# A change to a kernel

A Trainium2 kernel in Tile. Each change is traced through the code before it is run; then its result is given, and at the end why.

## The inputs

From the reference program:

~~~python
D_MODEL = 1024
BATCH = 1
SEQ = 256
DEPTH = 2
N_EVEN = (DEPTH + 1) // 2
N_ODD = DEPTH // 2
GROUP_WIDTH = D_MODEL // 2
RET_HEADS = 4
RET_HEAD_DIM = GROUP_WIDTH // RET_HEADS
RET_W = RET_HEADS * RET_HEAD_DIM
RET_THETA = 10000.0
DIFF_HEADS = 4
DIFF_HEAD_DIM = GROUP_WIDTH // (2 * DIFF_HEADS)
DIFF_V_DIM = 2 * DIFF_HEAD_DIM
DIFF_QK_W = 2 * DIFF_HEADS * DIFF_HEAD_DIM
DIFF_V_W = DIFF_HEADS * DIFF_V_DIM
ROPE_THETA = 500000.0
DIFF_ROT_DIM = DIFF_HEAD_DIM // 4
MLA_HEADS = 4
MLA_Q_RANK = 256
MLA_KV_RANK = 128
MLA_NOPE = 64
MLA_ROPE = 32
MLA_V = GROUP_WIDTH // MLA_HEADS
GLA_HEADS = 4
GLA_K_DIM = GROUP_WIDTH // 2 // GLA_HEADS
GLA_V_DIM = GROUP_WIDTH // GLA_HEADS
GLA_K_W = GLA_HEADS * GLA_K_DIM
GLA_V_W = GLA_HEADS * GLA_V_DIM
GLA_GATE_RANK = 16
GLA_TAU = 16.0
CHUNK = 64
Q_BLOCK = 128
N_GROUPS = 4
EXPERTS_PER_GROUP = 8
N_EXPERTS = N_GROUPS * EXPERTS_PER_GROUP
TOP_K_IN_GROUP = 2
D_EXPERT = 512
MOE_BLOCK = 128
ALPHA = (2.0 * DEPTH) ** 0.25
def setup_inputs(seed=0):
    out = dict(first_inputs(seed))
    for name, value in second_inputs(seed + 1).items():
        if name != "x":
            out[name + "_2"] = value
    return out
def setup_inputs(seed=0):
    import zlib
    import numpy as np
    out = dict(_drawn_inputs(seed))
    spreads = {}
    factors = {'ev_lk1': 4.819,
     'ev_lq2': 4.931,
     'ev_subln': 7.935,
     'od_q_norm': 8.0,
     'od_w_uq': 2.907,
     'od_kv_norm': 8.0,
     'od_gla_w2_f': 3.676,
     'od_gla_w2_b': 3.193,
     'od_gla_norm': 8.0,
     'moe_b_grp': 8.0,
     'moe_b_exp': 8.0,
     'norm1_g_2': 2.796,
     'b_gate_2': 8.0,
     'conv_b_2': 5.992,
     'd_skip_2': 30.979,
     'ssd_norm_g_2': 4.185,
     'q_norm_g_2': 8.0,
     'k_norm_g_2': 8.0,
     'sinks_2': 8.0}
    for name, (base, spread) in spreads.items():
        noise = np.random.default_rng([zlib.crc32(name.encode()), seed]).standard_normal(out[name].shape)
        drawn = base * np.exp(spread * noise) if base else spread * noise
        out[name] = jnp.asarray(drawn.astype(out[name].dtype))
    for name, factor in factors.items():
        out[name] = (out[name] * factor).astype(out[name].dtype)
    return out
~~~

## The kernel

This version passes the check below. Parts that the changes do not touch are left out, as marked.

~~~python
import math
import numpy as np
import concourse.bass as bass
import concourse.bacc as bacc
import concourse.tile as tile
from concourse import mybir
from concourse.bass import ds
F32 = mybir.dt.float32
F32R = mybir.dt.float32r
I32 = mybir.dt.int32
U8 = mybir.dt.uint8
AF = mybir.ActivationFunctionType
ALU = mybir.AluOpType
AX = mybir.AxisListType
PSUM = bass.MemoryType.PSUM
DRAM = bass.MemoryType.DRAM
P = 128
D = 1024
T = 256
ALPHA = 4.0 ** 0.25
LN_EPS = 1e-5
EPS = 1e-6
NH_F = 2048
NW = 4
NV = 4
NT2 = 3
NT4 = 2
NX = 4
NH = 9
# ... lines 30 to 36 left out
def const_tables():
# ... lines 38 to 40 left out
    def rope(dim, theta, n):
        inv = np.power(f(theta), -np.arange(0, dim, 2, dtype=f) / f(dim)).astype(f)
        ang = np.arange(n, dtype=f)[:, None] * inv[None, :]
        return np.cos(ang).astype(f).T, np.sin(ang).astype(f).T
# ... lines 45 to 50 left out
    a += [np.tile(cd, (2, 1)), np.tile(sd, (2, 1))]
# ... lines 52 to 68 left out
    c2, s2 = np.tile(np.concatenate([co, co], 0), (2, 1)), np.tile(np.concatenate([-si, si], 0), (2, 1))
# ... lines 70 to 77 left out
    kk = np.arange(P)[None, :]
# ... lines 79 to 97 left out
    for r in (np.arange(1, 65), np.arange(4, 0, -1), np.arange(8, 0, -1), np.arange(7), np.arange(32)):
        m.append(np.tile(r.astype(f), (P, 1)))
    c["cst_m"] = np.concatenate(m, 1).astype(f)
    return c
class K:
    def __init__(self, tc, A, es):
        self.tc, self.nc, self.A = tc, tc.nc, A
        self.base = es.enter_context(tc.tile_pool(name="base", bufs=1))
        self.ps = es.enter_context(tc.tile_pool(name="ps", bufs=1, space=PSUM))
        self.dr = es.enter_context(tc.tile_pool(name="dr", bufs=1, space=DRAM))
        self.big = None
        self.n = 0
        self.wring, self.wn = [], 0
        self.ident = self.base.tile([P, P], F32, name="ident", tag="ident", bufs=1)
        self.dma(self.ident, A["ident"])
        self.ones = self.base.tile([P, P], F32, name="ones", tag="ones", bufs=1)
        self.nc.gpsimd.memset(self.ones, 1.0)
    def set_ring(self, tags):
        self.wring, self.wn = tags, 0
    def wslot(self):
        tag, n, pool, f = self.wring[self.wn % len(self.wring)]
        self.wn += 1
        return pool.tile([P, f], F32, name=self.nm("w"), tag=tag, bufs=n)
    def nm(self, s):
        self.n += 1
        return f"{s}_{self.n}"
    def c_tile(self, shape, tag, dt=F32):
        return self.big.tile(shape, dt, name=self.nm(tag), tag="c_" + tag, bufs=1)
    def tl(self, shape, tag, bufs, dt=F32):
        return self.big.tile(shape, dt, name=self.nm(tag), tag=tag, bufs=bufs)
    def H(self, dt=F32):
        return self.big.tile([P, NH_F], dt, name=self.nm("H"), tag="H", bufs=NH)
    def scratch(self, first, n):
        self.sc, self.sc0, self.scn, self.sci = self.tl([P, 2048], "S", 1), first, n, 0
        return self.sc
    def t1(self):
        a = self.sc0 + 256 * (self.sci % self.scn)
        self.sci += 1
        return self.sc[:, a : a + 256]
    def pd(self, n=512):
        return self.ps.tile([P, 512], F32, name=self.nm("pd"), tag="pd", bufs=4)
    def pq(self, n=512):
        return self.ps.tile([P, 512], F32, name=self.nm("pq"), tag="pq", bufs=4)
    def dma(self, out, in_, eng=None):
        return (eng or self.nc.sync).dma_start(out, in_)
    def mm(self, out, l, r, start=True, stop=True, **kw):
        return self.nc.tensor.matmul(out, l, r, start=start, stop=stop, **kw)
    def tr(self, out, in_):
        return self.nc.tensor.transpose(out, in_, self.ident[: in_.shape[0], : in_.shape[0]])
    def act(self, out, in_, func, **kw):
        return self.nc.scalar.activation(out, in_, func, **kw)
    def acopy(self, out, in_):
        return self.nc.scalar.copy(out, in_)
    def tt(self, out, a, b, op):
        return self.nc.vector.tensor_tensor(out=out, in0=a, in1=b, op=op)
    def mul(self, out, a, b):
        return self.tt(out, a, b, ALU.mult)
    def add(self, out, a, b):
        return self.tt(out, a, b, ALU.add)
    def sub(self, out, a, b):
        return self.tt(out, a, b, ALU.subtract)
    def ts(self, out, a, s1, op0, s2=None, op1=None):
        if op1 is None:
            return self.nc.vector.tensor_scalar(out=out, in0=a, scalar1=s1, scalar2=None, op0=op0)
        return self.nc.vector.tensor_scalar(out=out, in0=a, scalar1=s1, scalar2=s2, op0=op0, op1=op1)
    def stt(self, out, a, s, b, op0, op1):
        return self.nc.vector.scalar_tensor_tensor(out=out, in0=a, scalar=s, in1=b, op0=op0, op1=op1)
    def red(self, out, a, op, axis=AX.X):
        return self.nc.vector.tensor_reduce(out=out, in_=a, axis=axis, op=op)
    def rsqrt(self, v, shape, tag="rsq", eps=0.0):
        i = self.tl(shape, tag + "_i", 1, I32)
        y = self.tl(shape, tag + "_y", 2)
        t = self.tl(shape, tag + "_t", 1)
        x = self.tl(shape, tag + "_h", 1)
        self.root(y, i, t, x, v, eps)
        return y
# ... lines 174 to 186 left out
    def hilo(self, hi, lo, src):
        self.acopy(hi, src)
        self.sub(lo, src, hi)
    def mm3(self, out, lh, ll, rh, rl, start, stop, **kw):
        self.mm(out, lh, rh, start=start, stop=False, **kw)
        self.mm(out, lh, rl, start=False, stop=False, **kw)
        self.mm(out, ll, rh, start=False, stop=stop, **kw)
    def wload(self, src, n, eng=None):
        kk = src.shape[1]
        v = self.wslot()[:, : kk * n].rearrange("p (k f) -> p k f", k=kk)
        self.dma(v, src, eng)
        return v
    def wsplit(self, v):
        kk, n = v.shape[1], v.shape[2]
        hi = self.big.tile([P, 2048], F32R, name=self.nm("Xh"), tag="X", bufs=NX)
        lo = self.big.tile([P, 2048], F32R, name=self.nm("Xl"), tag="X", bufs=NX)
        h = hi[:, : kk * n].rearrange("p (k f) -> p k f", k=kk)
        l = lo[:, : kk * n].rearrange("p (k f) -> p k f", k=kk)
        self.hilo(h, l, v)
        return h, l
# ... lines 207 to 224 left out
    def bcast_row(self, row, n):
        r = self.tl([P, 512], "t2k", NT2)[0:1]
        self.dma(r[:, :n], row)
        out = []
        for o in range(0, n, 512):
            ps = self.pq()
            self.mm(ps[:, : min(512, n - o)], self.ones[0:1, :], r[:, o : min(o + 512, n)])
            out.append(ps)
        return out
    def ln_stats(self, r, n_t=2):
        V = self.nc.vector
        st = self.tl([P, 2, 2, 6], "ln_st", 2)
        mv = self.tl([P, 2, 2], "ln_mv", 2)
        for i in range(n_t):
            for c in range(2):
                V.bn_stats(st[:, i, c, :], r[:, i, c * 512 : (c + 1) * 512])
            V.bn_aggr(mv[:, i, :], st[:, i, :, :].rearrange("p a b -> p (a b)"))
        y = self.rsqrt(mv[:, :, 1], [P, 2], "lnr", LN_EPS)
        return mv[:, :, 0], y
    def ln_norm(self, out, r, between=None):
        mu, rs = self.ln_stats(r)
        nb = self.tl([P, 2], "ln_nb", 2)
        self.stt(nb, mu, -1.0, rs, ALU.mult, ALU.mult)
        if between is not None:
            between(nb, rs)
        self.act(out[:, 0], r[:, 0], AF.Identity, scale=rs[:, 0:1], bias=nb[:, 0:1])
        self.ts(out[:, 1], r[:, 1], rs[:, 1:2], ALU.mult, nb[:, 1:2], ALU.add)
        return nb, rs
def wview(w, c0, n, lay):
    v = w[:, c0 : c0 + n]
    if lay == "pk":
        return v.rearrange("(p k) f -> p k f", p=P)
    return v.rearrange("(k p) f -> p k f", p=P)
def loads(k, w, c0, npc=512, lay="pk"):
    src = wview(w, c0, npc, lay)
    return [k.wload(src[:, h : h + 4, :], npc) for h in range(0, src.shape[1], 4)]
def dense_fm(k, w, c0, xh, xl, evac, npc=512, lay="pk", N=T, cols=None, pre=None):
    src = wview(w, c0, npc, lay)
    nk = src.shape[1]
    if cols is None:
        cols = [slice(a, min(npc, a + P)) for a in range(0, npc, P)]
    ps = [k.pd() for _ in cols]
    for h in range(0, nk, 4):
        wh, wl = k.wsplit(pre[h // 4] if pre else k.wload(src[:, h : h + 4, :], npc))
        for m, c in enumerate(cols):
            o = ps[m][: c.stop - c.start, :N]
            for q in range(4):
                kk = h + q
                k.mm3(o, wh[:, q, c], wl[:, q, c], xh[:, kk, :], xl[:, kk, :], kk == 0, kk == nk - 1)
    for m, c in enumerate(cols):
        evac(m, ps[m][: c.stop - c.start, :N])
def dense_tm(k, w, c0, xh, xl, evac, npc=512, lay="pk"):
    src = wview(w, c0, npc, lay)
    nk = src.shape[1]
    ps = [k.pd(), k.pd()]
    for h in range(0, nk, 4):
# ... lines 281 to 291 left out
def mixer_a(k, x_tm, moe):
# ... lines 293 to 303 left out
    dec = k.tl([P, 8], "a_dec", 1)
    k.dma(dec[:, 0:4], A["ev_ret_decay_f"][0:1, :].to_broadcast([P, 4]))
    k.dma(dec[:, 4:8], A["ev_ret_decay_b"][0:1, :].to_broadcast([P, 4]))
    la = k.tl([P, 8], "a_la", 1)
    k.act(la, dec, AF.Exp)
    k.ts(la, la, -1.0, ALU.mult)
    lq = k.t1().rearrange("p (a b) -> p a b", a=4)
    for i, n in enumerate(["ev_lq1", "ev_lk1", "ev_lq2", "ev_lk2"]):
        k.dma(lq[:, i], A[n][0:1, :].to_broadcast([P, 64]))
    lp = k.t1()[:, :P].rearrange("p (a b) -> p a b", a=2)
    k.mul(lp, lq[:, 0::2], lq[:, 1::2])
# ... lines 315 to 320 left out
    sub = k.tl([P, 128], "a_sub", 1)
    k.dma(sub, A["ev_subln"][0:1, :].to_broadcast([P, 128]))
    k.ts(sub, sub, 1.0 - lam_init, ALU.mult)
    lsc = k.tl([P, 1], "a_lsc", 1)
# ... lines 325 to 334 left out
    def rot_ret(dst):
        def f(j, ps):
            t1 = k.t1()
            t2 = k.t1()
            k.mul(t1, ps, cosr)
            k.mul(t2[0:64], ps[64:128], sinr[0:64])
            k.mul(t2[64:128], ps[0:64], sinr[64:128])
            k.add(dst[:, j], t1, t2)
        return f
    shuf = [(i + 8) % 16 if i < 16 else i for i in range(32)]
    def rot_diff(dst):
        def f(j, ps):
            t1 = k.t1()
            t2 = k.t1()
            nc.vector.stream_shuffle(out=t2, in_=ps, mask=shuf)
            k.mul(t1, ps, cosd)
            k.mul(t2, t2, sind)
            k.add(dst[:, j], t1, t2)
        return f
    def cp(dst):
        return lambda i, ps: k.acopy(dst[:, i], ps)
    def silu2(i, ps):
        th = k.tl([P, 512], "t2k", NT2)
        k.act(th, ps, AF.Tanh, scale=0.5)
        k.stt(rg[:, i], th, 1.0, ps, ALU.add, ALU.mult)
# ... lines 360 to 366 left out
    for h in range(4):
        sv = []
        for m in range(2):
            s_ps = k.pq()
            r = slice(m * 64, (m + 1) * 64)
            for tt in range(2):
                k.mm(s_ps[:, tt * T : (tt + 1) * T], qTd[r, h, tt * P : (tt + 1) * P], kTd[r, h, :])
            sv.append(s_ps.rearrange("p (i t) -> p i t", i=2))
        nm = k.tl([P, 2, 2], "sm_m", 3)
        for m in range(2):
# ... lines 377 to 446 left out
class OutProj:
    def __init__(self, k, mx, w, x_tm):
        self.k, self.mx, self.x = k, mx, x_tm
        self.w = w.rearrange("(k p) f -> p k f", p=P)
        self.hi, self.lo = hi, lo = k.H(F32R), k.H(F32R)
        self.h = hi[:, :2048].rearrange("p (k t) -> p k t", k=8)
        self.l = lo[:, :2048].rearrange("p (k t) -> p k t", k=8)
        self.r = k.H()[:, :2048].rearrange("p (i d) -> p i d", i=2)
        self.ps = [[None, None], [None, None]]
    def part(self, ks, first, feed=None):
# ... lines 457 to 465 left out
        for c in range(2):
# ... lines 467 to 480 left out
            if feed:
                feed(self.r, c)
def bc(ap, shape):
    return ap.to_broadcast(shape)
class Moe:
    def __init__(self, k, l):
        self.k, self.l = k, l
    def prep(self):
        k, l, A, V = self.k, self.l, self.k.A, self.k.nc.vector
# ... lines 490 to 499 left out
        b36 = k.tl([P, 36], "m_b36", 1)
        k.dma(b36[:, 0:4], A["moe_b_grp"][l : l + 1, :].to_broadcast([P, 4]))
        k.dma(b36[:, 4:36], A["moe_b_exp"][l : l + 1, :].to_broadcast([P, 32]))
        rows = k.c_tile([P, 2048], "phase")
        k.dma(rows[:, 0:1024], A["ln1_g"][l : l + 1].to_broadcast([P, 1024]))
        k.dma(rows[:, 1024:2048], A["ln1_b"][l : l + 1].to_broadcast([P, 1024]))
        ps = k.pq()
        k.tr(ps[:, 0:16], gr)
# ... lines 508 to 522 left out
        V.tensor_copy(lt[:, 1], k.ones)
        self.lt = lt
        self.rT = self.lps = None
    def feed(self, r, c):
        k, V = self.k, self.k.nc.vector
        if self.rT is None:
            self.rT = k.H()[:, :2048].rearrange("p (k t) -> p k t", k=8)
            self.lps = [k.pq(), k.pq()]
        for j in range(2 * c, 2 * c + 2):
            ps = k.pq()
            for m in range(2):
                kk = 2 * j + m
                for i in range(2):
                    k.tr(ps[:, (2 * m + i) * P : (2 * m + i + 1) * P], r[:, i, kk * P : (kk + 1) * P])
            v = ps.rearrange("p (k t) -> p k t", k=2)
            k.acopy(self.rT[:, 2 * j], v[:, 0])
            V.tensor_copy(self.rT[:, 2 * j + 1], v[:, 1])
        for kk in range(4 * c, 4 * c + 4):
            for i in range(2):
                k.mm(self.lps[i][:, 0:36], self.rT[:, kk, i * P : (i + 1) * P], self.wgb[:, 0, kk, :],
                     start=kk == 0, stop=kk == 7)
    def run(self, r_in, bufs, then=None):
        return moe(self.k, self.l, r_in, bufs, self.gb, self.rows, self.csb, self.lps, self.lt, then)
def moe(k, l, r_in, bufs, gb, rows, csb, lps, lt, then):
    A, nc = k.A, k.nc
    V = nc.vector
    wg, wu, wd = A["moe_w_gate"][l], A["moe_w_up"][l], A["moe_w_down"][l]
    cst = k.c_m
    iota1 = cst[:, 128:192]
    rev4, rev8 = cst[:, 192:196], cst[:, 196:204]
    iota7, iota32 = cst[:, 204:211], cst[:, 211:243]
    def ld(src, kk, n):
        w = k.wslot()[:, : kk * n].rearrange("p (k f) -> p k f", k=kk)
        k.dma(w, src)
        return w
    def load_pair(es):
        out = [([], [], []) for _ in es]
        for n, (w, kk, h) in enumerate([(wg, 8, 0), (wg, 8, 1), (wu, 8, 0), (wu, 8, 1), (wd, 4, 0), (wd, 4, 1)]):
            for j, e in enumerate(es):
                v = w[e].rearrange("(p k) f -> p k f", p=P)[:, h * kk // 2 : (h + 1) * kk // 2, :]
                out[j][n // 2].append(ld(v, kk // 2, v.shape[2]))
        return out
    ws0 = load_pair([0, 1])
    xn, xh, xl = (t[:, :2048].rearrange("p (i d) -> p i d", i=2) for t in bufs)
    L = k.tl([P, 2, 36], "m_L", 1)
    def logits(nb, rs):
        for i in range(2):
            k.stt(L[:, i], csb[:, 0], nb[:, i : i + 1], csb[:, 1], ALU.mult, ALU.add)
            k.stt(L[:, i], lps[i][:, 0:36], rs[:, i : i + 1], L[:, i], ALU.mult, ALU.add)
    k.ln_norm(xn, r_in, logits)
    sc = k.tl([P, 64], "m_sc", 1)
    col = lambda j: sc[:, 2 * j : 2 * j + 2]
    def first_max(v, rev, mx, t, oh, tmp):
        sh = list(v.shape)
        r = rev[:, None, :] if len(sh) == 3 else rev[:, None, None, :]
        last = lambda a: bc(a.unsqueeze(len(sh) - 1), sh)
        k.red(mx, v, ALU.max)
        k.tt(tmp, v, last(mx), ALU.is_equal)
        k.mul(tmp, tmp, bc(r, sh))
        k.red(t, tmp, ALU.max)
        k.tt(oh, tmp, last(t), ALU.is_equal)
    big = lambda n: k.tl([P, 2, 4, 8], n, 1)
    ev4 = L[:, :, 4:36].rearrange("p i (g e) -> p i g e", g=4)
    oh1, oh2, t8, ing2 = big("m_oh1"), big("m_oh2"), big("m_t8"), big("m_ing2")
    m4 = k.tl([P, 4, 2, 4], "m_m4", 1)
    first_max(ev4, rev8, m4[:, 0], m4[:, 2], oh1, t8)
    k.stt(ing2, oh1, -3.0e38, ev4, ALU.mult, ALU.add)
    first_max(ing2, rev8, m4[:, 1], m4[:, 2], oh2, t8)
    ohg = k.tl([P, 2, 4], "m_ohg", 1)
    t4 = k.tl([P, 2, 4], "m_t4", 1)
    gl = L[:, :, 0:4]
    first_max(gl, rev4, col(0), col(9), ohg, t4)
    sel = k.tl([P, 2, 32], "m_sel", 1, F32R)
    v48 = lambda t: t.rearrange("p i (g e) -> p i g e", g=4)
    og = bc(ohg[:, :, :, None], [P, 2, 4, 8])
    k.add(v48(sel), oh1, oh2)
    k.mul(v48(sel), v48(sel), og)
    perm = lambda t, i, c: t[:, i].rearrange("t (k p) -> t k p", k=8)[:, :, c // 8 : c // 8 + 64]
    for i in range(2):
        for c in range(0, 1024, 512):
            k.hilo(perm(xh, i, c), perm(xl, i, c), xn[:, i, c : c + 512].rearrange("t (p k) -> t k p", k=8))
    pps = k.pq()
    for j in range(2):
        k.mm(pps[:, 64 * j : 64 * j + 64], lt[:, j], sel.rearrange("p i e -> p (i e)"))
    pos = k.tl([P, 2, 32], "m_pos", 1)
# ... lines 608 to 626 left out
    G = k.tl([P, 2, 32], "m_G", 1)
# ... lines 628 to 657 left out
    V.tensor_copy(ev[:, 7:8], cin[:, 31:32])
    evi = k.tl([P, 8], "m_evi", 2, I32)
    V.tensor_copy(evi, ev)
    k.mul(ot, ov, b7(cex))
    base = k.tl([P, 7], "m_base", 1)
    k.red(base, ot, ALU.add)
    k.sub(base, base, iota7)
    k.ts(base, base, 64.0, ALU.mult, -64.0, ALU.add)
    pov, gov = k.tl([P, 2, 7], "m_pov", 1), k.tl([P, 2, 7], "m_gov", 1)
    for i in range(2):
        k.mul(ot, ov, b7(pos[:, i]))
        k.red(pov[:, i], ot, ALU.add)
        k.add(pov[:, i], pov[:, i], base)
        k.mul(ot, ov, b7(G[:, i]))
        k.red(gov[:, i], ot, ALU.add)
    r_out = xn
    def residual(pt):
        al = k.tl([P, 1], "m_al", 1)
        k.ts(al, pt[:, 1, 255:256], 0.0, ALU.mult, ALPHA, ALU.add)
        for i in range(2):
            k.stt(r_out[:, i], xn[:, i], al, rows[:, 0:1024], ALU.mult, ALU.mult)
            k.stt(r_out[:, i], rows[:, 1024:2048], al, r_out[:, i], ALU.mult, ALU.add)
    def gather(pt, n, out):
        per = 512 // n
        for j in range(0, 8, per):
            ps = k.pq()
            for m in range(per):
                o = ps[:, m * n : (m + 1) * n]
                f = slice((j + m) * P, (j + m + 1) * P)
                for i in range(2):
                    k.mm(o, xh[:, i, f], pt[:, i], start=i == 0, stop=False)
                    k.mm(o, xl[:, i, f], pt[:, i], start=False, stop=i == 1)
            for m in range(per):
                kk = j + m
                k.act(out[:, kk], ps[:, m * n : (m + 1) * n], AF.Identity, scale=gb[:, 0, kk : kk + 1], bias=gb[:, 1, kk : kk + 1])
    def gate_up(ws, xg, s0):
        gu = []
        for m in range(2):
            ps = k.pd()
            for kk in range(8):
                for j in range(2):
                    k.mm(ps[64 * j : 64 * j + 64, :], xg[:, kk, s0 + 64 * j : s0 + 64 * j + 64], ws[j][m][kk // 4][:, kk % 4, :],
                         start=kk == 0, stop=kk == 7)
            gu.append(ps)
        return gu
    def hidden(g, u):
        th = k.tl([P, 512], "t2k", NT2)
        hh = k.tl([P, 512], "t2k", NT2)
        k.act(th, g, AF.Tanh, scale=0.5)
        k.stt(hh, th, 1.0, g, ALU.add, ALU.mult)
        k.mul(hh, hh, u)
        tp = k.pq()
        for q in range(4):
            k.tr(tp[:, q * P : (q + 1) * P], hh[:, q::4])
        hT = k.tl([P, 4, P], "m_hT", 1)
        k.acopy(hT, tp.rearrange("p (q m) -> p q m", q=4))
        return hT
    def down(ws, hT, gs):
        yp = [k.pd(), k.pd()]
        for q in range(4):
            for c in range(2):
                for j in range(2):
                    k.mm(yp[c][64 * j : 64 * j + 64, :], hT[:, q, 64 * j : 64 * j + 64],
                         ws[j][2][q // 2][:, q % 2, c * 512 : (c + 1) * 512], start=q == 0, stop=q == 3)
        yh, yl = k.tl([P, 1024], "t4k", NT4, F32R), k.tl([P, 1024], "t4k", NT4, F32R)
        for c in range(2):
            s = slice(c * 512, (c + 1) * 512)
            k.act(yh[:, s], yp[c], AF.Identity, scale=gs)
            k.stt(yl[:, s], yp[c], gs, yh[:, s], ALU.mult, ALU.subtract)
        return yh, yl
    def scatter(oh, yh, yl):
        for i in range(2):
            for c in range(2):
                s = slice(c * 512, (c + 1) * 512)
                ps = k.pq()
                k.mm(ps, oh[:, i * P : (i + 1) * P], yh[:, s], start=True, stop=False)
                k.mm(ps, oh[:, i * P : (i + 1) * P], yl[:, s], start=False, stop=True)
                k.add(r_out[:, i, s], r_out[:, i, s], ps)
    def onehots(pos_v, g_v, n):
        pt = k.tl([P, 2, n * 64], "m_P", 1, F32R)
        pg = k.tl([P, 2, n * 64], "m_PG", 1)
        v = lambda t: t.rearrange("p i (e s) -> p i e s", e=n)
        for i in range(2):
            sh = [P, n, 64]
            io = bc(iota1[:, None, :], sh)
            k.tt(v(pt)[:, i], io, bc(pos_v[:, i, :, None], sh), ALU.is_equal)
            k.mul(v(pg)[:, i], v(pt)[:, i], bc(g_v[:, i, :, None], sh))
        return pt, pg
    def transposed(pg, o):
        ps = k.pq()
        for i in range(2):
            k.tr(ps[:, i * P : (i + 1) * P], pg[:, i, o : o + P])
        return ps[:, :T]
    def slots(pg, o):
        ps = transposed(pg, o)
        oh, gs = k.tl([P, T], "m_pgT", 2, F32R), k.tl([P, 1], "m_gs", 2)
        k.red(gs, ps, ALU.add)
        k.ts(oh, ps, 0.0, ALU.is_gt)
        return oh, gs
    def hots(q):
        return onehots(pos[:, :, 4 * q : 4 * q + 4], G[:, :, 4 * q : 4 * q + 4], 4)
    def gathered(pt):
        xg = k.H()[:, :2048].rearrange("p (k s) -> p k s", k=8)
        gather(pt, 256, xg)
        return xg
    pt, pg = hots(0)
    xg = gathered(pt)
    residual(pt)
    prev = None
    with k.tc.manual_schedule(engines={mybir.EngineType.PE}):
        for p in range(16):
            q, o = p // 2, P * (p % 2)
            ws = load_pair([2 * p, 2 * p + 1]) if p else ws0
            g, u = gate_up(ws, xg, o)
            oh, gs = slots(pg, o)
            if o and q < 7:
                pt, pg = hots(q + 1)
                xg = gathered(pt)
            hT = hidden(g, u)
            if prev is not None:
                scatter(*prev)
            prev = (oh, *down(ws, hT, gs))
        scatter(*prev)
    if then is not None:
        then()
    k.wn = 0
    n_ov = nc.values_load(evi[0:1, 7:8], min_val=0, max_val=7)
    with k.tc.For_i(0, n_ov, 1) as it:
        pc = k.tl([P, 2, 1], "m_pc", 1)
        gc = k.tl([P, 2, 1], "m_gc", 1)
        V.tensor_copy(pc, pov[:, :, ds(it, 1)])
        V.tensor_copy(gc, gov[:, :, ds(it, 1)])
        e = nc.sync.value_load(evi[0:1, ds(it, 1)], min_val=0, max_val=31)
        ws = ([], [], [])
        for n, (w, kk, h) in enumerate([(wg, 8, 0), (wg, 8, 1), (wu, 8, 0), (wu, 8, 1), (wd, 4, 0), (wd, 4, 1)]):
            v = w[ds(e, 1)][0].rearrange("(p k) f -> p k f", p=P)[:, h * kk // 2 : (h + 1) * kk // 2, :]
            ws[n // 2].append(ld(v, kk // 2, v.shape[2]))
        pt, pg = onehots(pc, gc, 1)
        xg = k.H()[:, :512].rearrange("p (k s) -> p k s", k=8)
        gather(pt, 64, xg)
        half = lambda t, j: t[64 * j : 64 * j + 64]
        pg2 = k.tl([P, 2, 2, 64], "m_P", 1)
        V.tensor_copy(pg2, pg[:, :, None, :].to_broadcast([P, 2, 2, 64]))
        pgT = k.tl([P, T], "m_pgT", 2)
        k.acopy(pgT, transposed(pg2.rearrange("p i j s -> p i (j s)"), 0))
        gu = []
        for m in range(2):
            ps = k.pd()
            for kk in range(8):
                for j in range(2):
                    k.mm(half(ps, j)[:, :256], xg[:, kk, :], ws[m][kk // 4][:, kk % 4, 256 * j : 256 * j + 256],
                         start=kk == 0, stop=kk == 7)
            gu.append(ps[:, :256])
        g, u = gu
        th = k.tl([P, 512], "t2k", NT2)[:, :256]
        hh = k.tl([P, 512], "t2k", NT2)[:, :256]
        k.act(th, g, AF.Tanh, scale=0.5)
        k.stt(hh, th, 1.0, g, ALU.add, ALU.mult)
        k.mul(hh, hh, u)
        hT = k.tl([P, 4, 64], "m_hT", 1)
        for j in range(2):
            tp = k.pq()
            for q in range(4):
                k.mm(half(tp, j)[:, 64 * q : 64 * q + 64], half(hh, j)[:, q::4], half(k.ident, j)[:, 64 * j : 64 * j + 64])
            k.acopy(half(hT, j), half(tp, j)[:, :256].rearrange("p (q m) -> p q m", q=4))
        y = k.tl([P, 512], "t2k", NT2)
        yp = k.pd()
        for q in range(4):
            for j in range(2):
                k.mm(half(yp, j), hT[:, q], ws[2][q // 2][:, q % 2, 512 * j : 512 * j + 512], start=q == 0, stop=q == 3)
        k.acopy(y, yp)
        for i in range(2):
            for j in range(2):
                ps = k.pq()
                k.mm(ps, half(pgT, j)[:, i * P : (i + 1) * P], half(y, j))
                o = r_out[:, i, j * 512 : (j + 1) * 512]
                k.add(o, o, ps)
    return r_out
def mixer_c(k, x_tm, xh, xl, moe):
    A, nc = k.A, k.nc
    V = nc.vector
    w_in = A["od_w_in"][0]
    cst = k.c_tile([P, 2048], "phase")
    k.dma(cst[:, 0 : 2 * T + P], A["cst_c"])
    cosm, sinm, uin = cst[:, 0:T], cst[:, T : 2 * T], cst[:, 2 * T : 2 * T + P]
    uex = k.c_m[:, 0:128]
    sc = k.scratch(768, 5)
    lvt = k.tl([P, 8, P], "m_lt", 1, U8)
    lvf = k.tl([P, 1024], "t4k", NT4)
    k.dma(lvf, A["cst_lv"])
    nc.gpsimd.tensor_copy(lvt, lvf.rearrange("p (l t) -> p l t", l=8))
    qn, kn = k.tl([P, 2], "c_qn", 1), k.tl([P, 1], "c_kn", 1)
    k.dma(qn, A["od_q_norm"][0].rearrange("(p k) -> p k", p=P))
    k.dma(kn, A["od_kv_norm"][0].rearrange("(p k) -> p k", p=P))
    gn = k.tl([P, 128], "a_sub", 1)
    k.dma(gn, A["od_gla_norm"][0:1, :].to_broadcast([P, 128]))
    k.ts(gn, gn, 0.5, ALU.mult)
    w2 = cst[:33, 1152:1664]
    nc.gpsimd.memset(w2, 0.0)
    k.dma(w2[0:16, 0:256], A["od_gla_w2_f"][0])
    k.dma(w2[16:32, 256:512], A["od_gla_w2_b"][0])
    k.dma(w2[32:33, 0:256], A["od_gla_b_f"][0:1, :])
    k.dma(w2[32:33, 256:512], A["od_gla_b_b"][0:1, :])
    lrT = cst[:33, 640:896]
    nc.gpsimd.memset(lrT[32:33], 1.0)
    dense_fm(k, w_in, 1952, xh, xl, lambda m, ps: k.acopy(lrT[0:32], ps), npc=32)
    la = k.H()[:, :1024].rearrange("p (i c) -> p i c", i=2)
    for i in range(2):
        z = k.pq()
        k.mm(z, lrT[:, i * P : (i + 1) * P], w2)
        e = k.tl([P, 512], "t2k", NT2)
        k.act(e, z, AF.Abs)
        k.act(e, e, AF.Exp, scale=-1.0)
        k.act(e, e, AF.Ln, bias=1.0)
        k.ts(la[:, i], z, 0.0, ALU.min, 1.0 / 16, ALU.mult)
        k.stt(la[:, i], e, -1.0 / 16, la[:, i], ALU.mult, ALU.add)
    qk = k.H()
    gq = qk[:, 0:512].rearrange("p (d t) -> p d t", d=2)
    gk = qk[:, 512:1024].rearrange("p (d t) -> p d t", d=2)
    krt = cst[:, 896:1152]
    def ev_q(m, ps):
        if m == 0:
            t1, t2 = k.t1(), k.t1()
            V.stream_shuffle(out=t2[0:32], in_=ps, mask=[(i + 16) % 32 for i in range(32)])
            k.mul(t1[64:96], ps, cosm[64:96])
            k.mul(t2[64:96], t2[0:32], sinm[64:96])
            k.add(krt[64:96], t1[64:96], t2[64:96])
        else:
            k.act(gq[:, m - 1], ps, AF.Identity, scale=0.125)
# ... lines 887 to 906 left out
    S = Sx[:, 0:1024].rearrange("p (b c t) -> p b c t", b=2, c=4)
    S2 = Sx[:, 1024:2048].rearrange("p (b c t) -> p b c t", b=2, c=4)
    q512, k512 = qk[:, 0:512], qk[:, 512:1024]
    def scores(ql, kl, evac, cross=False):
        for b in range(2):
            r = slice(64 * b, 64 * b + 64)
            ps = k.pq()
            for d in range(2):
                for i in range(2):
                    ti = 1 - i if cross else i
                    k.mm(ps[:, (2 * d + i) * P : (2 * d + i + 1) * P], kl[r, d * T + i * P : d * T + (i + 1) * P],
                         ql[r, d * T + ti * P : d * T + (ti + 1) * P])
            evac(b, ps.rearrange("p (c t) -> p c t", c=4))
# ... lines 920 to 928 left out
    scores(ql, kl, lambda b, ps: k.acopy(S2[:, b], ps), cross=True)
    for n, h in enumerate((64, 32, 16, 8, 4, 2, 1)):
        nb = 512 // (2 * h)
        vw = lambda t: t.rearrange("p (n a h) -> p n a h", a=2, h=h)
# ... lines 933 to 935 left out
        for a in range(2):
            k.sub(vw(xx)[:, :, a], vw(cf)[:, :, a], m1(cf, 0, h - 1).to_broadcast([P, nb, h]))
            k.sub(vw(yy)[:, :, a], vw(cb)[:, :, a], m1(cb, 1, 0).to_broadcast([P, nb, h]))
        ql, kl = k.tl([P, 512], "t2k", NT2), k.tl([P, 512], "t2k", NT2)
        k.act(vw(ql)[:, :, 0], vw(yy)[:, :, 0], AF.Exp, scale=-1.0)
# ... lines 941 to 945 left out
        def evac(b, ps, n=n):
            if n == 0:
                V.tensor_copy(S[:, b], ps)
            else:
                V.copy_predicated(S[:, b], lvt[:, n : n + 1, :].to_broadcast([P, 4, P]), ps)
        scores(ql, kl, evac)
    scores(q512, k512, lambda b, ps: V.copy_predicated(S[:, b], lvt[:, 7:8, :].to_broadcast([P, 4, P]), ps))
    wuq = k.wload(A["od_w_uq"][0].rearrange("(p k) f -> p k f", p=P), 384)
    wukv = k.wload(A["od_w_ukv"][0][:, None, :], 768)[:, 0]
# ... lines 955 to 976 left out
    vm = k.H()[:, :1024].rearrange("p (i c) -> p i c", i=2)
    nc.gpsimd.tensor_copy(kT[64:96], krt[64:96, None, :].to_broadcast([32, 4, T]))
    for hp in range(2):
        ps, pk = k.pq(), k.pq()
# ... lines 981 to 987 left out
        V.stream_shuffle(out=t2[0:96], in_=ps[0:96], mask=[(i + 16) % 32 for i in range(32)])
        qd = qT[0:96, 2 * hp : 2 * hp + 2]
        tb = lambda t: t[0:96, None, :].to_broadcast([96, 2, T])
        k.mul(v2(t2[0:96]), v2(t2[0:96]), tb(sinm))
        k.mul(qd, v2(ps[0:96]), tb(cosm))
# ... lines 993 to 1037 left out
    def silu2(i, ps):
        th = k.tl([P, 512], "t2k", NT2)
        k.act(th, ps, AF.Tanh, scale=0.5)
        k.stt(gg[:, i], th, 1.0, ps, ALU.add, ALU.mult)
# ... lines 1042 to 1060 left out
NM = 16
def params(k, l, pool, raw):
    A = k.A
    tl = lambda shape, tag: pool.tile(shape, F32, name=k.nm(tag), tag=f"{tag}{l}", bufs=1)
# ... lines 1065 to 1083 left out
    hp = tl([32, 3], "hp")
    for j, n in enumerate(("dt_bias_2", "a_log_2", "d_skip_2")):
        k.dma(hp[:, j : j + 1], A[n][l].rearrange("(h o) -> h o", o=1))
    k.act(hp[:, 1:2], hp[:, 1:2], AF.Exp)
    k.ts(hp[:, 1:2], hp[:, 1:2], -1.0, ALU.mult)
    sk = tl([P, 16], "sk")
    k.dma(sk, A["sinks_2"][l : l + 1, :].to_broadcast([P, 16]))
    return dict(cw=cw, cb=pb[:, 0:32], n1=pb[:, 32:40], n2=pb[:, 40:48], sg=pb[:, 48:64], bg=pb[:, 64:80],
                qg=pb[:, 80:81], kg=pb[:, 81:82], qgp=pb[:, 82:83], kgp=pb[:, 83:84],
                dtb=hp[:, 0:1], a=hp[:, 1:2], d=hp[:, 2:3], sink=sk)
class Block2:
    def __init__(self, k, big, prm):
        self.k, self.big, self.prm, self.ss = k, big, [prm], None
        self.cst = big.tile([P, C2W], F32, name="cst2", tag="cst2", bufs=1)
        k.dma(self.cst, k.A["cst_2"])
        self.k1024 = big.tile([P, P], F32, name="k1024", tag="k1024", bufs=1)
        k.nc.gpsimd.memset(self.k1024, 1.0 / 1024)
        self.xmb = [big.tile([P, P], F32, name=f"xmb{i}", tag=f"xmb{i}", bufs=1) for i in range(2)]
        for t in self.xmb:
            k.nc.gpsimd.memset(t, 0.0)
    def c(self, n):
        a, b = C2[n]
        return self.cst[:, a:b]
    def tl(self, shape, tag, bufs, dt=F32):
        return self.big.tile(shape, dt, name=self.k.nm(tag), tag=tag, bufs=bufs)
    def U(self, dt=F32):
        return self.tl([P, 8, L2], "U", 7, dt)
    def Z(self, dt=F32):
        return self.tl([P, 4, L2], "Z", 9, dt)
    def row(self):
        return self.tl([P, L2], "row", 3)
    def skip(self, prm):
        k = self.k
        de = self.tl([32, 16], "de", 1)
        k.ts(de, self.c("e16")[:32], prm["d"], ALU.mult)
        ps = k.pq()
        k.mm(ps[:, 0:16], self.c("hsel")[:32], de)
        prm["dsk"] = self.tl([P, 16], "dsk", 2)
        k.act(prm["dsk"], ps[:, 0:16], AF.Identity, scale=0.5)
    def scaled(self, h, g, n0, row=None):
        k = self.k
        xh, xl = self.U(F32R), self.U(F32R)
        for j in range(8):
            if row is None:
                k.act(xh[:, j, n0:], h[:, j, n0:], AF.Identity, scale=g[:, j : j + 1])
                k.stt(xl[:, j, n0:], h[:, j, n0:], g[:, j : j + 1], xh[:, j, n0:], ALU.mult, ALU.subtract)
            else:
                t = self.tl([P, L2], "r1", 5)
                k.stt(t[:, n0:], h[:, j, n0:], g[:, j : j + 1], row[:, n0:], ALU.mult, ALU.mult)
                k.hilo(xh[:, j, n0:], xl[:, j, n0:], t[:, n0:])
        return xh, xl
    def sum_sq(self, h, n0, js):
        k = self.k
        if js[0] == 0:
            self.ss = k.pd() if self.ss is None else k.pq()
        for j in js:
            sq = self.tl([P, L2], "r1", 5)
            k.act(sq[:, n0:], h[:, j, n0:], AF.Square)
            k.mm(self.ss[:, n0:L2], self.k1024, sq[:, n0:], start=j == 0, stop=j == 7)
    def inv_rms(self, n0):
        k, ps = self.k, self.ss
        r = self.row()
        self.rsqrt(r[:, n0:], ps[:, n0:L2], [P, L2 - n0])
        return r
    def rsqrt(self, y, v, shape):
        i, t, x = (self.tl([P, L2], "r1", 5, d)[: shape[0], : shape[1]] for d in (I32, F32, F32))
        self.k.root(y, i, t, x, v, EPS)
    def dense(self, w, cols, xh, xl, n0, evac, nk=8, pairs=False, whole=False):
# ... lines 1152 to 1156 left out
        for q0 in range(0, nk, 4):
            if npc < 256:
                wt = self.tl([P, 4, npc], "wd", 2)
                k.dma(wt, src[:, q0 : q0 + 4, :])
            else:
                wt = k.wload(src[:, q0 : q0 + 4, :], npc)
            for c0 in range(0, npc, 256):
# ... lines 1164 to 1167 left out
                k.hilo(hv, lv, wt[:, :, c0:c1])
                for m, c in enumerate(cols):
                    if not (c0 <= c.start - a < c1):
                        continue
# ... lines 1172 to 1179 left out
        if pairs:
            for m in range(0, len(cols), 2):
                evac(m, [p[:, :L2] for p in ps[m : m + 2]])
            return
        for m, c in enumerate(cols):
            evac(m, ps[m][: c.stop - c.start, :L2])
    @staticmethod
    def cols(a, n):
        return [slice(x, x + P) for x in range(a, a + n, P)]
    def conv_silu(self, ps, dst, ct, prm):
        k = self.k
        w = prm["cw"]
        acc = [self.tl([P, L2], "r1", 5) for _ in ps]
        for i, p in enumerate(ps):
            k.act(acc[i], p, AF.Identity, scale=w[:, 3, ct + i : ct + i + 1], bias=prm["cb"][:, ct + i : ct + i + 1])
        for d in (1, 2, 3):
            for i, p in enumerate(ps):
                k.stt(acc[i][:, d:], p[:, : L2 - d], w[:, 3 - d, ct + i : ct + i + 1], acc[i][:, d:], ALU.mult, ALU.add)
        for i, a in enumerate(acc):
            th = self.tl([P, L2], "r1", 5)
            k.act(th, a, AF.Tanh)
            k.stt(dst[i], th, 1.0, a, ALU.add, ALU.mult)
    def layer(self, l, h, n0):
        k, nc, A = self.k, self.k.nc, self.k.A
        V = nc.vector
# ... lines 1205 to 1208 left out
        N = L2 - n0
# ... lines 1210 to 1214 left out
        cs_d = k.dr.tile([32, L2], F32, name=k.nm("csd"), tag="csd", bufs=2)
        cst, ncs, ncm = self.tl([P, 2, 32], "cst", 1), self.tl([P, 32], "ncs", 1), self.tl([P, 8], "ncm", 1)
        segs = ((0, 16), (16, 144), (144, 272))
        def ev_dt(m, ps):
# ... lines 1219 to 1226 left out
            k.ts(u, u, -1.0, ALU.add)
            k.ts(z, u, 0.0, ALU.is_equal)
            k.add(u, u, z)
            V.reciprocal(u, u)
# ... lines 1231 to 1235 left out
            tp = k.pq()
            for i, (a, b) in enumerate(segs):
                k.tr(tp[: b - a, i * 64 : i * 64 + 64], dd[:, a:b])
            k.acopy(tk[:16, 0], tp[:16, 0:64])
# ... lines 1240 to 1246 left out
            tp = k.pq()
            for i, (a, b) in enumerate(segs):
                k.tr(tp[: b - a, i * 32 : i * 32 + 32], cs[:, a:b])
            k.acopy(cst, tp[:, 32:96].rearrange("p (i h) -> p i h", i=2))
# ... lines 1251 to 1258 left out
        def stat4(ps, srcs, w, first, last, n1):
            sq = []
            for src in srcs:
                if src is not None:
                    sq.append(self.tl([P, L2], "r1", 5))
                    k.act(sq[-1][:, n1:], src, AF.Square)
            zero = self.c("sh")[:, 28:60]
            for m in (3, 2, 1, 0):
                on = srcs[m] is not None
                i = k.mm(ps[32 * m : 32 * m + 32, n1:L2], w if on else zero, sq[m if on else 0][:, n1:], start=first, stop=last)
                if m < 3:
                    k.tc.keep_in_program_order(i)
        def stat_y(hf):
            if hf == 0:
                self.ys = k.pq()
            for u in range(2):
                stat4(self.ys, [xs[hf][:, 2 * g + u, n0:] for g in range(4)], self.c("sy")[:, 27 - hf : 59 - hf],
                      hf == 0 and u == 0, hf == 1 and u == 1, n0)
        def stats(ps, n1):
            rs = self.row()
            self.rsqrt(rs[:, n1:], ps[:, n1:L2], [P, L2 - n1])
            return rs
        yh, yl = [], []
        def ynorm(hf, rs):
            yh.append(self.U(F32R))
            if hf == 0:
                lo = self.U(F32R)
# ... lines 1286 to 1290 left out
            for g in range(4):
                q = slice(32 * g, 32 * g + 32)
                k.mm(gps[g][:, n0:L2], k.ident[q, 32 * g + hf : 32 * g + hf + 1].to_broadcast([32, P]), rs[q, n0:])
            for g in range(4):
                gp = gps[g]
# ... lines 1296 to 1309 left out
                def ev_z(m, ps):
                    th = self.tl([P, L2], "r1", 5)
                    k.act(th[:, n0:], ps[:, n0:], AF.Tanh, scale=0.5)
                    k.stt(zt[:, m, n0:], th[:, n0:], 1.0, ps[:, n0:], ALU.add, ALU.mult)
# ... lines 1314 to 1327 left out
            def f(_, ps):
                if not qs:
                    qs.append(k.pq())
                n = 4 if b < 2 else 2
                for m in range(4):
                    k.acopy(qkv[b][:, m, n1:], ps[m][:, n1:])
                stat4(qs[0], [ps[m][:, n1:] if m < n else None for m in range(4)],
                      self.c("sh")[:, 26 - 2 * b : 58 - 2 * b], b == 2, b == 1, n1)
                g, gp = (prm["qg"], prm["qgp"]) if b < 2 else (prm["kg"], prm["kgp"])
                for m in range(0, n, 2):
                    self.rotary([qkv[b][:, m], qkv[b][:, m + 1]], g, gp, n1)
# ... lines 1339 to 1351 left out
            def ev_a(m, ps, c=c):
                t = 4 * c + m
                k.acopy(acv(t)[:, n0:], ps[:, n0:])
# ... lines 1355 to 1358 left out
            def ev_g(m, ps, j=j):
                t = 4 * j + m
                k.act(gv_(t)[:, n0:], ps[:, n0:], AF.Tanh, scale=0.5, bias=prm["bg"][:, t : t + 1])
# ... lines 1362 to 1366 left out
            def ev_b(m, ps, c=c):
                t = 4 * c + m
                x = self.tl([P, L2], "r1", 5)
                k.stt(x[:, n0:], gv_(8 + t)[:, n0:], 1.0, ps[:, n0:], ALU.add, ALU.mult)
                y = self.tl([P, L2], "r1", 5)
                k.stt(y[:, n0:], gv_(t)[:, n0:], 1.0, acv(t)[:, n0:], ALU.add, ALU.mult)
                k.add(x[:, n0:], x[:, n0:], y[:, n0:])
                k.hilo(mh[:, t, n0:], ml[:, t, n0:], x[:, n0:])
            self.dense(A["w_attn_down_2"][l], self.cols(512 * c, 512), ohv, olv, n0, ev_b)
        for c in range(2):
            def ev_o(m, ps, c=c):
                t = 4 * c + m
                k.stt(h[:, t, n0:], ps[:, n0:], 0.5, h[:, t, n0:], ALU.mult, ALU.add)
                self.sum_sq(h, n0, [t])
# ... lines 1381 to 1390 left out
                def ev_u(m, ps, j=j):
                    t = 4 * j + m
                    x = self.tl([P, L2], "r1", 5)
                    k.act(x[:, n0:], ps[:, n0:], AF.Relu)
                    k.act(x[:, n0:], x[:, n0:], AF.Square)
                    k.hilo(uh[t // 8][:, t % 8, n0:], ul[t // 8][:, t % 8, n0:], x[:, n0:])
                self.dense(A["w_mlp_up_2"][l], self.cols(2048 * half + 512 * j, 512), lambda j: hgh[:, j], lambda j: hgl[:, j], n0, ev_u)
            for c in range(2):
                def ev_d(m, ps, c=c):
                    t = 4 * c + m
                    x = self.tl([P, L2], "r1", 5)
                    k.mul(x[:, n0:], ps[:, n0:], r2[:, n0:])
                    k.add(h[:, t, n0:], h[:, t, n0:], x[:, n0:])
                    if l == 0 and half == 1:
                        self.sum_sq(h, 0, [t])
# ... lines 1406 to 1416 left out
        pm, pt = k.pq(), k.pq()
# ... lines 1418 to 1467 left out
    def rotary(self, xs, g, gp, n0):
        k = self.k
        pss = [k.pq() for _ in xs]
        for x, ps in zip(xs[::-1], pss[::-1]):
            k.mm(ps[:, n0:L2], self.c("perm"), x[:, n0:])
        for x, ps in zip(xs, pss):
            t = self.tl([P, L2], "r1", 5)
            k.stt(t[:, n0:], ps[:, n0:L2], gp, self.c("sin")[:, n0:], ALU.mult, ALU.mult)
            k.stt(x[:, n0:], x[:, n0:], g, self.c("cos")[:, n0:], ALU.mult, ALU.mult)
            k.add(x[:, n0:], x[:, n0:], t[:, n0:])
    def attention(self, qkv, oh, ol, rs, prm, n0):
        k, nc = self.k, self.k.nc
        V = nc.vector
        qt = lambda j: qkv[j // 4][:, j % 4]
        am = self.c("am")
        tiles = ((144, 128), (16, 128)) + (((0, 16),) if n0 == 0 else ())
# ... lines 1484 to 1586 left out
def body(tc, A, out):
    from contextlib import ExitStack
    with ExitStack() as es:
# ... lines 1590 to 1592 left out
        with tc.tile_pool(name="b1", bufs=1) as b1:
# ... lines 1594 to 1601 left out
            mt, gc = k.base.tile([P, 8, NM], F32, name="mt"), k.base.tile([P, 2, 2, 8], F32, name="gc")
            prm, rows = {}, []
            def gains_0():
                rows.append(k.H()[:, :2048].rearrange("p (a d) -> p a d", a=2))
                for a, n in enumerate(("ln2_g", "ln2_b")):
                    k.dma(rows[0][:, a], A[n][0:1].to_broadcast([P, D]))
                    k.dma(gc[:, 0, a], A[n][0].rearrange("(p k) -> p k", p=P))
# ... lines 1609 to 1646 left out
        with tc.tile_pool(name="b2", bufs=1) as b2:
# ... lines 1648 to 1670 left out
_INS = ['x', 'ev_w_in', 'ev_ret_decay_f', 'ev_ret_decay_b', 'ev_lq1', 'ev_lk1', 'ev_lq2', 'ev_lk2', 'ev_subln', 'ev_w_out',
# ... lines 1672 to 1676 left out
def kernel(**inputs):
# ... lines 1678 to 1681 left out
    for name in _INS + list(tables):
        a = np.ascontiguousarray(tables[name] if name in tables else inputs[name])
        arrays[f"in_{name}"] = a
        A[name] = nc.dram_tensor(f"in_{name}", a.shape, mybir.dt.from_np(a.dtype), kind="ExternalInput").ap()
    out = nc.dram_tensor("out_0", (1, T, D), F32, kind="ExternalOutput").ap()
# ... lines 1687 to 1691 left out
~~~

## The check

Each version is built for the chip and then run in the instruction-level simulator with its race detector on. The run must end, and the outputs must be finite and agree with the reference within bounds. A version can fail by a data race, a semaphore race, a deadlock, NaN or inf, wrong values, a read of memory that it has not written, or a refusal by the build. The simulator fills memory that was never written with NaN and refuses most reads of bytes that still belong to an earlier tile. Tile gives a tile its slot at its first write; tiles of one tag take their slots in the order in which the code first writes them, while other ready work may be reordered; a deadlock over slots is found when the kernel is built.

## Change 1, to the kernel above

~~~diff
--- before.py
+++ after.py
@@ -562,6 +562,12 @@
                 v = w[e].rearrange("(p k) f -> p k f", p=P)[:, h * kk // 2 : (h + 1) * kk // 2, :]
                 out[j][n // 2].append(ld(v, kk // 2, v.shape[2]))
         return out
+    def load_one(e):
+        ws = ([], [], [])
+        for n, (w, kk, h) in enumerate([(wg, 8, 0), (wg, 8, 1), (wu, 8, 0), (wu, 8, 1), (wd, 4, 0), (wd, 4, 1)]):
+            v = w[ds(e, 1)][0].rearrange("(p k) f -> p k f", p=P)[:, h * kk // 2 : (h + 1) * kk // 2, :]
+            ws[n // 2].append(ld(v, kk // 2, v.shape[2]))
+        return ws
     ws0 = load_pair([0, 1])
     xn, xh, xl = (t[:, :2048].rearrange("p (i d) -> p i d", i=2) for t in bufs)
     L = k.tl([P, 2, 36], "m_L", 1)
@@ -768,6 +774,8 @@
         for p in range(16):
             q, o = p // 2, P * (p % 2)
             ws = load_pair([2 * p, 2 * p + 1]) if p else ws0
+            if p == 15:
+                wsx = load_one(nc.sync.value_load(evi[0:1, 0:1], min_val=0, max_val=31))
             g, u = gate_up(ws, xg, o)
             oh, gs = slots(pg, o)
             if o and q < 7:
@@ -777,29 +785,20 @@
             if prev is not None:
                 scatter(*prev)
             prev = (oh, *down(ws, hT, gs))
+            if p == 14:
+                ptx, pgx = k.tl([P, 2, 64], "m_Px", 1, F32R), k.tl([P, 2, 2, 64], "m_PGx", 1)
+                for i in range(2):
+                    k.ts(ptx[:, i], iota1, pov[:, i, 0:1], ALU.is_equal)
+                    k.ts(pgx[:, i], ptx[:, i : i + 1].to_broadcast([P, 2, 64]), gov[:, i, 0:1], ALU.mult)
+                xgx = k.tl([P, 8, 64], "m_P", 1)
+                gather(ptx, 64, xgx)
+                ohx = k.tl([P, T], "m_pgx", 1)
+                k.acopy(ohx, transposed(pgx.rearrange("p i j s -> p i (j s)"), 0))
         scatter(*prev)
     if then is not None:
         then()
-    k.wn = 0
-    n_ov = nc.values_load(evi[0:1, 7:8], min_val=0, max_val=7)
-    with k.tc.For_i(0, n_ov, 1) as it:
-        pc = k.tl([P, 2, 1], "m_pc", 1)
-        gc = k.tl([P, 2, 1], "m_gc", 1)
-        V.tensor_copy(pc, pov[:, :, ds(it, 1)])
-        V.tensor_copy(gc, gov[:, :, ds(it, 1)])
-        e = nc.sync.value_load(evi[0:1, ds(it, 1)], min_val=0, max_val=31)
-        ws = ([], [], [])
-        for n, (w, kk, h) in enumerate([(wg, 8, 0), (wg, 8, 1), (wu, 8, 0), (wu, 8, 1), (wd, 4, 0), (wd, 4, 1)]):
-            v = w[ds(e, 1)][0].rearrange("(p k) f -> p k f", p=P)[:, h * kk // 2 : (h + 1) * kk // 2, :]
-            ws[n // 2].append(ld(v, kk // 2, v.shape[2]))
-        pt, pg = onehots(pc, gc, 1)
-        xg = k.H()[:, :512].rearrange("p (k s) -> p k s", k=8)
-        gather(pt, 64, xg)
+    def extra(ws, xg, pgT):
         half = lambda t, j: t[64 * j : 64 * j + 64]
-        pg2 = k.tl([P, 2, 2, 64], "m_P", 1)
-        V.tensor_copy(pg2, pg[:, :, None, :].to_broadcast([P, 2, 2, 64]))
-        pgT = k.tl([P, T], "m_pgT", 2)
-        k.acopy(pgT, transposed(pg2.rearrange("p i j s -> p i (j s)"), 0))
         gu = []
         for m in range(2):
             ps = k.pd()
@@ -832,6 +831,24 @@
                 k.mm(ps, half(pgT, j)[:, i * P : (i + 1) * P], half(y, j))
                 o = r_out[:, i, j * 512 : (j + 1) * 512]
                 k.add(o, o, ps)
+    n_ov = nc.values_load(evi[0:1, 7:8], min_val=0, max_val=7)
+    with k.tc.If(n_ov > 0):
+        extra(wsx, xgx, ohx)
+        k.wn = 0
+        with k.tc.For_i(1, n_ov, 1) as it:
+            pc = k.tl([P, 2, 1], "m_pc", 1)
+            gc = k.tl([P, 2, 1], "m_gc", 1)
+            V.tensor_copy(pc, pov[:, :, ds(it, 1)])
+            V.tensor_copy(gc, gov[:, :, ds(it, 1)])
+            ws = load_one(nc.sync.value_load(evi[0:1, ds(it, 1)], min_val=0, max_val=31))
+            pt, pg = onehots(pc, gc, 1)
+            xg = k.H()[:, :512].rearrange("p (k s) -> p k s", k=8)
+            gather(pt, 64, xg)
+            pg2 = k.tl([P, 2, 2, 64], "m_P", 1)
+            V.tensor_copy(pg2, pg[:, :, None, :].to_broadcast([P, 2, 2, 64]))
+            pgT = k.tl([P, T], "m_pgT", 2)
+            k.acopy(pgT, transposed(pg2.rearrange("p i j s -> p i (j s)"), 0))
+            extra(ws, xg, pgT)
     return r_out
 def mixer_c(k, x_tm, xh, xl, moe):
     A, nc = k.A, k.nc
~~~

### Trace

**Step 1. The hunks in order.**
- Hunk 1 adds `load_one(e)`, with six `ld` calls and so six `wslot()` tiles of the weight ring. It is the old loop code moved.
- Hunk 2 calls it at `p == 15` with `nc.sync.value_load(evi[0:1, 0:1], ...)`, giving `wsx`.
- Hunk 3 adds the following at `p == 14`, after `down`: `ptx` (tag `m_Px`, F32R), `pgx` (`m_PGx`), `xgx` (`m_P`, [P,8,64]), `ohx` (`m_pgx`), one `gather`, and one `transposed`. That takes two `pq` banks.
- Hunk 3 also turns the compute part of the loop body into `extra(ws, xg, pgT)`.
- Hunk 4 adds `If(n_ov > 0)` holding `extra(wsx, xgx, ohx)`, `k.wn = 0`, and `For_i(1, n_ov, 1)` with the old preparation.

**Step 2. Are `pov`, `gov` and `evi` written before the new reads?**
`V.tensor_copy(evi, ev)`, the `pov` loop with `k.add(pov[:, i], pov[:, i], base)`, and `k.red(gov[:, i], ot, ALU.add)` all stand above `residual`, before `hots(0)`. The `p == 14` block and the `p == 15` load come later. Tile tracks both reads, and the register load of `evi` on the sync engine already existed in the old loop.

**Step 3. Is `evi[0]` in range when nothing overflows?**
The old code read it only when `n_ov >= 1`, but the new code reads it always. The lines that form `ev[:, 0:7]` are left out. `iota32` and the pattern `k.mul(ot, ov, b7(...))`, `k.red(..., ALU.add)` suggest a sum over a one-hot, which would give 0, but that stays unconfirmed. A wrong expert there would not reach the output, because `extra` is skipped. Only the range 0..31 matters.

**Step 4. Values of the prepared overflow tile.**
- Old trip 0: `pc = pov[:, :, 0]`, and `pt` is `iota1 == pc` for each i.
- New: `k.ts(ptx[:, i], iota1, pov[:, i, 0:1], ALU.is_equal)` gives [P,64] for i = 0, 1, with the same values.
- Old `pg` was `pt * gc`, doubled along j into `pg2`.
- New: `ptx[:, i : i + 1].to_broadcast([P, 2, 64])` times `gov[:, i, 0:1]` into `pgx[:, i]`, which is [P,2,64], is the same doubled tile.
- `gather(ptx, 64, xgx)` has per = 8, so one `ps` holds 8 × 64 = 512 columns and all eight `xgx[:, kk]` are written.
- `transposed(..., 0)` reads `pg[:, i, 0:128]`, the whole of each row, and returns 256 columns for `ohx` [P,256].

The values match trip 0 exactly.

**Step 5. Are the operands legal?**
The scalar operands are [P,1] fp32 in SBUF, on the data's own partitions. All SBUF inputs of the new `p == 14` instructions start at partition 0. The F32R output `ptx` comes from a vector instruction, as `pt` does from `k.tt`. Its matmul partner `xh` or `xl` is written by `k.hilo` in the same way as for the other gathers. `xgx` is F32, as `xg` from `k.H()` was. In `extra`, `half(pgT, j)` with `half(y, j)` covers partitions 0–63 and 64–127 on both sides. Nothing illegal appears.

**Step 6. Does `xgx` in the single `m_P` slot overlap a live `pt`?**
- Quarter q = 7 is made at p = 13: `pt, pg = hots(7)`, then `gathered(pt)`.
- `pt` is read by `k.mul(v(pg)...)` and by that gather, both issued at p = 13.
- At p = 14 and p = 15, `slots` reads `pg` (`m_PG`), not `pt`. No further `hots` comes, since `q < 7` is false.

The first write of `xgx` at p = 14 therefore waits only for instructions already ahead of it. `residual` read the first `pt` long before.

**Step 7. PE order under `manual_schedule`.**
At p = 14 the order is gate_up, slots, transposes of hidden, scatter of 13, down of 14, then the new 16 × 2 matmuls and two transposes, then gate_up of 15. Their inputs `xh`, `xl`, `ptx` and `pgx` depend on nothing later on the PE. The two `pq` banks follow the scatter's banks, whose readers are `k.add` instructions with inputs already issued. `down(14)` holds two `pd` banks that `gs` and `yh` evacuate. `yh` and `yl` fill `t4k` (two slots), and `scatter(*prev)` of 13 freed these before. No cycle forms.

**Step 8. PSUM bits and banks.**
The Trainium skill's PSUM page says a starting matmul clears bits over a whole bank of its quadrants, and data stays. In `gather` each 64-column group runs all four of its matmuls before the next group starts, so no open partial sum is lost. Bank sharing between engines is serialised by Tile per tile.

**Step 9. The weight slots at p = 15.**
`load_pair([30, 31])` takes 12 positions, and `wsx` takes the next 6. Suppose the ring has just 12. Then `wsx` waits for the first six tiles of pair 15, which `gate_up(15)` releases without needing `wsx`. A larger ring makes it wait on pair 14. Either way this ends. `k.wn` now stands 6 positions further on when `then()` is called. `before_next` and the ring's tags are left out, so a clash between its loads and `k.wn = 0` cannot be shown.

**Step 10. Slots across the `If`.**
`xgx` and `wsx` are first written outside, last read in `extra` inside the `If`, and the inner loop then needs `m_P` (`onehots(pc, gc, 1)`) and ring slots. Would the release of `xgx` fall only after the `If`? A release depends on all accessors, and all readers of `xgx` precede the loop in program order. If the builder places such a release outside the conditional, `m_P` with one slot would block at build. The printed lines do not decide that placement. The question stays open as the main risk.

**Step 11. Trip counts.**
- n_ov = 0: the `If` is skipped and `r_out` has only the main scatters.
- n_ov = 1: `extra` runs once, and the loop from 1 to 1 has no trip.
- n_ov = 3: `extra` runs, then it = 1 and 2.
- n_ov = 7: it = 1..6, inside the 7 columns.

Each overflow tile is added once.

**Step 12. Space and the removed waits.**
The new tags cost 512 + 1024 + 1024 = 2560 bytes per partition. The total cannot be formed from the printed lines. The removed block held no explicit waits. In the loop, `pt` and then `pg2` share `m_P` in sequence, and `pg2` reads `pg` only, as before. `extra` no longer touches `m_P` except through its `xg` argument on the first call.

**Step 13. Weighing.**
No printed line yields wrong data, an unwritten read or an unordered access. The riskiest new access is `xgx` in `m_P`. Its write is closed by `if o and q < 7`, which ends the use of `pt` at p = 13. Its release before the nested loop rests on all readers being in `extra` ahead of `For_i`. The forecast is a pass, with a build-time slot deadlock around the `If` as the chief alternative.

Verdict before the run: it passes the check (chance of passing: 60 in 100).

### Result

The version deadlocked.

~~~text
DeadlockException: Deadlock detected!
Tile m_P_769_3986 (needed by I-3949, BassTileLoopBlock from kernel.py::838) is waiting for a slot of tag 'm_P' of pool 'b1' (bufs=1); all of that tag's slots are held by m_P_704_3652.
If the tiles on a line above must be live at the same time, raise bufs= for their tag or give some of them another tag.
  line 1704, in kernel: with tile.TileContext(nc) as tc:
~~~

## Trying a fix

Step 10 found it: `m_P_704` is `xgx`, written outside the `If`, and its release misses the nested `For_i`, whose block I-3949 needs `m_P_769`, the loop's `pt`. The loop must follow the `If`, with a bound never below 1; ring slots need the same order.

~~~diff
--- before.py
+++ after.py
@@ -663,6 +663,7 @@
     k.red(ev[:, 0:7], ot, ALU.add)
     V.tensor_copy(ev[:, 7:8], cin[:, 31:32])
-    evi = k.tl([P, 8], "m_evi", 2, I32)
-    V.tensor_copy(evi, ev)
+    evi = k.tl([P, 9], "m_evi", 2, I32)
+    V.tensor_copy(evi[:, 0:8], ev)
+    k.ts(evi[:, 8:9], ev[:, 7:8], 1.0, ALU.max)
     k.mul(ot, ov, b7(cex))
     base = k.tl([P, 7], "m_base", 1)
@@ -776,5 +777,7 @@
             ws = load_pair([2 * p, 2 * p + 1]) if p else ws0
             if p == 15:
+                wn, k.wn = k.wn, 0
                 wsx = load_one(nc.sync.value_load(evi[0:1, 0:1], min_val=0, max_val=31))
+                k.wn = wn
             g, u = gate_up(ws, xg, o)
             oh, gs = slots(pg, o)
@@ -835,19 +838,20 @@
     with k.tc.If(n_ov > 0):
         extra(wsx, xgx, ohx)
-        k.wn = 0
-        with k.tc.For_i(1, n_ov, 1) as it:
-            pc = k.tl([P, 2, 1], "m_pc", 1)
-            gc = k.tl([P, 2, 1], "m_gc", 1)
-            V.tensor_copy(pc, pov[:, :, ds(it, 1)])
-            V.tensor_copy(gc, gov[:, :, ds(it, 1)])
-            ws = load_one(nc.sync.value_load(evi[0:1, ds(it, 1)], min_val=0, max_val=31))
-            pt, pg = onehots(pc, gc, 1)
-            xg = k.H()[:, :512].rearrange("p (k s) -> p k s", k=8)
-            gather(pt, 64, xg)
-            pg2 = k.tl([P, 2, 2, 64], "m_P", 1)
-            V.tensor_copy(pg2, pg[:, :, None, :].to_broadcast([P, 2, 2, 64]))
-            pgT = k.tl([P, T], "m_pgT", 2)
-            k.acopy(pgT, transposed(pg2.rearrange("p i j s -> p i (j s)"), 0))
-            extra(ws, xg, pgT)
+    k.wn = 0
+    n_end = nc.values_load(evi[0:1, 8:9], min_val=1, max_val=7)
+    with k.tc.For_i(1, n_end, 1) as it:
+        pc = k.tl([P, 2, 1], "m_pc", 1)
+        gc = k.tl([P, 2, 1], "m_gc", 1)
+        V.tensor_copy(pc, pov[:, :, ds(it, 1)])
+        V.tensor_copy(gc, gov[:, :, ds(it, 1)])
+        ws = load_one(nc.sync.value_load(evi[0:1, ds(it, 1)], min_val=0, max_val=31))
+        pt, pg = onehots(pc, gc, 1)
+        xg = k.H()[:, :512].rearrange("p (k s) -> p k s", k=8)
+        gather(pt, 64, xg)
+        pg2 = k.tl([P, 2, 2, 64], "m_P", 1)
+        V.tensor_copy(pg2, pg[:, :, None, :].to_broadcast([P, 2, 2, 64]))
+        pgT = k.tl([P, T], "m_pgT", 2)
+        k.acopy(pgT, transposed(pg2.rearrange("p i j s -> p i (j s)"), 0))
+        extra(ws, xg, pgT)
     return r_out
 def mixer_c(k, x_tm, xh, xl, moe):
~~~

Every reader of `xgx`, `ohx` and `wsx` now ends with the `If`, so their slots can be released before the loop block asks for `m_P` and ring slots. `wsx` takes ring positions 0 to 5, which the loop also uses, and `k.wn` keeps its old value when `then()` is called. A count of 0 or 1 gives no trip. The risks are the ninth `evi` column, the second register load and a slot clash in left-out lines. A pass is somewhat likelier than not. Chance of passing: 66 in 100.

The patched version passed the check.

The run confirms the combined patch, which was not run on a chip. It cures the fault for the check and gives up the `If` guard over the loop. Two claims are too strong. "The loop must follow the `If`": a tag of its own for `xgx` would also free `m_P`, space permitting, though that was not run and the ring slots that `wsx` holds could still block the loop. "ring slots need the same order" guesses at left-out ring lines. Neither the clamp nor the `k.wn` hunk is shown to be needed.

## Why change 1 failed

Tile schedules everything inside an `If` as a discrete unit. The message shows that an outer tile whose last reader is inside the unit still holds its slot when a nested loop asks for one, even though that reader stands ahead of the loop. The exact point at which the builder places the release is not printed. Before the change no `If` enclosed the loop, and the `m_P` tiles made before it were all last used ahead of it, so their slot could be released in time.

On a chip. The build stops while the instructions are being ordered, so no program exists and nothing reaches a chip.

The trace in hindsight. Step 10 asked the right question: "If the builder places such a release outside the conditional, `m_P` with one slot would block at build." It then left it open, and step 13 forecast a pass, with the release resting on "all readers being in `extra` ahead of `For_i`". That assumed that releases inside an `If` follow program order, as in straight code. Since an `If` is one unit to the scheduler, an outer tile read inside it is safely taken as held until the unit ends.

Step 7 is loose where it says that `gs` and `yh` evacuate the two `pd` banks: `gs` is only the scale, and the banks are read into `yh` and `yl`. This has no part in the failure.

Step 6 is right that no older `pt` blocks `xgx`. It looked only backwards in time. The patched version leaves `xgx` in `m_P` and ends the conditional before the loop takes that slot.

To carry over. When a change puts a loop inside a Tile `If`, list each tile written before the `If` and read inside it, and treat it as held until the whole block ends. Check that the slots of its tag that are left are enough for the tiles of that tag that the loop uses; with `bufs=1` none is left.
